# A change to a kernel

A Trainium2 kernel in Tile. Each change is traced through the code before it is run; then its result is given, and at the end why.

## The inputs

From the reference program:

~~~python
D_MODEL = 1024
BATCH = 1
SEQ = 256
DEPTH = 2
N_EVEN = (DEPTH + 1) // 2
N_ODD = DEPTH // 2
D_PLE = 256
EPS = 1e-6
CONV_GROUPS = 8
CONV_GROUP_DIM = 64
CONV_DIM = CONV_GROUPS * CONV_GROUP_DIM
CONV_WIDTH = 3
GMLP_HEADS = 8
GMLP_HEAD_DIM = 64
GMLP_DIM = GMLP_HEADS * GMLP_HEAD_DIM
GMLP_CHUNK = 128
EVEN_IN = 3 * CONV_DIM + 2 * GMLP_DIM
EVEN_MIX = CONV_DIM + GMLP_DIM
MLA_HEADS = 8
MLA_NOPE = 64
MLA_ROPE = 32
MLA_V = 64
MLA_QK = MLA_NOPE + MLA_ROPE
Q_LORA = 384
KV_LORA = 256
ROPE_THETA = 10000.0
ATTN_BLOCK = 128
MLSTM_HEADS = 4
MLSTM_QK = 64
MLSTM_V = 128
MLSTM_CHUNK = 64
ODD_IN = Q_LORA + KV_LORA + MLA_ROPE + 2 * MLSTM_HEADS * MLSTM_QK + 2 * MLSTM_HEADS * MLSTM_V + 2 * MLSTM_HEADS
ODD_MIX = MLA_HEADS * MLA_V + MLSTM_HEADS * MLSTM_V
D_FF = -(-8 * D_MODEL // (3 * 256)) * 256
DEPTH_2 = 1
N_MIXERS = 4
CONV_WIDTH_2 = 31
HGRN_EXPAND = 128
HGRN_HEADS = D_MODEL // HGRN_EXPAND
HGRN_CHUNK = 64
POOL_WINDOWS = (2, 4, 8, 16)
SB_HEADS = 16
def setup_inputs(seed=0):
    out = dict(first_inputs(seed))
    for name, value in second_inputs(seed + 1).items():
        if name != "x":
            out[name + "_2"] = value
    return out
def setup_inputs(seed=0):
    import zlib
    import numpy as np
    out = dict(_drawn_inputs(seed))
    spreads = {}
    factors = {'g_ple': 4.353,
     'ev_g_v': 3.758,
     'od_g_qa': 8.0,
     'od_g_kva': 8.0,
     'od_g_q': 8.0,
     'od_g_k': 8.0,
     'od_g_mh': 4.839,
     'ada_b_2': 5.266,
     'norm_mix_g_2': 8.0,
     'norm_ffn_g_2': 5.127,
     'conv_b_in_2': 8.0,
     'conv_b_dw_2': 8.0,
     'conv_ln_g_2': 8.0,
     'conv_ln_b_2': 8.0,
     'moe_b_rg_2': 8.0,
     'moe_b_re_2': 22.256}
    for name, (base, spread) in spreads.items():
        noise = np.random.default_rng([zlib.crc32(name.encode()), seed]).standard_normal(out[name].shape)
        drawn = base * np.exp(spread * noise) if base else spread * noise
        out[name] = __import__('jax').numpy.asarray(drawn.astype(out[name].dtype))
    for name, factor in factors.items():
        out[name] = (out[name] * factor).astype(out[name].dtype)
    return out
~~~

## The kernel

This version passes the check below. Parts that the changes do not touch are left out, as marked.

~~~python
import math
from contextlib import ExitStack
import concourse.bass as bass
import concourse.tile as tile
from concourse import mybir
from concourse._compat import with_exitstack
F32 = mybir.dt.float32
F32R = mybir.dt.float32r
BF16 = mybir.dt.bfloat16
I32 = mybir.dt.int32
AF = mybir.ActivationFunctionType
ALU = mybir.AluOpType
# ... lines 13 to 15 left out
D = 1024
DFF = 2816
EPS = 1e-6
NEG = -1e30
NEXP = 32
def row_bcast(ap, n, parts=128):
    return bass.AP(tensor=ap.tensor, offset=ap.offset, ap=[[0, parts], [1, n]])
@with_exitstack
def kernel_body(ctx, tc, A, out, stop=None):
    nc = tc.nc
    V, S, T, G, SP = nc.vector, nc.scalar, nc.tensor, nc.gpsimd, nc.sync
    ctx.enter_context(tc.manual_schedule())
    const = ctx.enter_context(tc.tile_pool(name="const", bufs=1))
    small = ctx.enter_context(tc.tile_pool(name="small", bufs=2))
# ... lines 30 to 36 stand in the diff
    def psum(tag):
        return ps.tile([128, 512], F32, name=tag, tag=tag, bufs={"mm": 4, "tp": 2, "aux": 2}[tag])
    def act(o, i, f, scale=1.0, bias=0.0, accum_out=None):
        if accum_out is None:
            return S.activation(o, i, f, bias=bias, scale=scale)
        return S.activation(o, i, f, bias=bias, scale=scale, accum_out=accum_out)
    def tt(o, a, b, op, e=None):
        return (e or V).tensor_tensor(o, a, b, op=op)
    def ts(o, a, s1, s2, op0, op1=None, e=None):
        if op1 is None:
            return (e or V).tensor_scalar(o, a, s1, None, op0=op0)
        return (e or V).tensor_scalar(o, a, s1, s2, op0=op0, op1=op1)
    def stt(o, a, s, b, op0, op1, accum_out=None):
        if accum_out is None:
            return V.scalar_tensor_tensor(o, a, s, b, op0=op0, op1=op1)
        return V.scalar_tensor_tensor(o, a, s, b, op0=op0, op1=op1, accum_out=accum_out)
# ... lines 53 to 58 stand in the diff
    pumping = [False]
    def pump(force=False):
        if pumping[0]:
            return
        pumping[0] = True
        while fills and (force or fills[0][0] <= count[0]):
            fills.pop(0)[1]()
        pumping[0] = False
    def fill(gap, fn):
        due = max(count[0], last_due[0]) + gap
        last_due[0] = due
        fills.append((due, fn))
    def flush():
        pump(force=True)
        last_due[0] = count[0]
    def mm(o, lhsT, rhs, start, stop_):
# ... lines 75 to 80 stand in the diff
        mm(o, x[0], w[1], False, False)
# ... lines 82 to 118 stand in the diff
    ident = const.tile([128, 128], F32, name="ident")
    G.memset(ident, 1.0)
    G.affine_select(out=ident, in_=ident, pattern=[[1, 128]], compare_op=ALU.is_equal, fill=0.0,
                    base=0, channel_multiplier=-1)
    mhalf = const.tile([128, 32], F32, name="mhalf")
    G.memset(mhalf, -0.5)
    upper = const.tile([128, 128], F32, name="upper")
    G.memset(upper, 1.0)
    G.affine_select(out=upper, in_=upper, pattern=[[1, 128]], compare_op=ALU.is_ge, fill=0.0,
                    base=0, channel_multiplier=-1)
    supper = const.tile([128, 128], F32, name="supper")
    G.memset(supper, 1.0)
    G.affine_select(out=supper, in_=supper, pattern=[[1, 128]], compare_op=ALU.is_gt, fill=0.0,
                    base=0, channel_multiplier=-1)
    cmask = const.tile([128, 256], F32, name="cmask")
    G.memset(cmask, 0.0)
    G.affine_select(out=cmask[:, 128:], in_=cmask[:, 128:], pattern=[[-1, 128]], compare_op=ALU.is_ge,
                    fill=NEG, base=0, channel_multiplier=1)
    ones = const.tile([128, 128], F32, name="ones")
    G.memset(ones, 1.0)
    col, ncol = col_plan()
    vc = const.tile([128, ncol], F32, name="vc")
    S.dma_start(vc, A["cols"])
    pos_i = const.tile([128, 2], I32, name="pos_i")
    S.dma_start(pos_i, A["pos"])
    rowp, nrow = row_plan()
    rows = const.tile([128, nrow], F32, name="rows")
    G.dma_start(rows, row_bcast(A["rows"], nrow))
# ... lines 147 to 150 left out
    l0 = ws_stack.enter_context(tc.tile_pool(name="l0", bufs=1))
# ... lines 152 to 154 left out
    def t512(name, pool, bufs=2):
# ... lines 156 to 160 left out
    G.dma_start(wsT, A["wsT"])
    gv_row = l0.tile([128, 512], F32, name="gv_row")
    G.dma_start(gv_row, row_bcast(A["g_v"], 512))
    ada_row = dram.tile([1, 6 * D], F32, name="ada_row")
    rstd = [None, None]
    junk = const.tile([128, D], BF16, name="junk")
    def power(o, i, n):
        G.tensor_tensor(o, i, mhalf[:, :n], op=ALU.pow)
    def norm_stat(h, want_half=False):
        ss = small.tile([128, 1], F32, name="ss", tag=f"ss{h}")
        act(junk, X[:, h, :], AF.Square, accum_out=ss)
        ms = small.tile([128, 1], F32, name="ms", tag=f"ms{h}")
        ts(ms, ss, 1.0 / D, EPS, MUL, ADD)
# ... lines 174 to 180 stand in the diff
            k = 4 * g + i
            act(dst[:, i, :], src[:, i, :], AF.Identity, scale=sc[:, k:k + 1],
                bias=0.0 if bi is None else bi[:, k:k + 1])
    def x_split(h, g, gcol, src, bi=None):
        xf = small.tile([128, 4, 128], F32, name="xf", tag="xf")
        affine(xf, src, g, vc[:, gcol:gcol + 8] if isinstance(gcol, int) else gcol, bi)
        sl = slice(4 * g, 4 * g + 4)
        V.tensor_copy(xTh[:, h, sl, :], xf)
        tt(xTl[:, h, sl, :], xf, xTh[:, h, sl, :].bitcast(F32), SUB)
    def x_transpose(h, g, gcol):
        tp = psum("tp").rearrange("p (k t) -> p k t", k=4)
        for i in range(4):
            k = 4 * g + i
            T.transpose(tp[:, i, :], X[:, h, k * 128:(k + 1) * 128], ident)
# ... lines 195 to 217 stand in the diff
        if by_half:
            blocks = [nxt(), nxt()]
            for h in range(2):
                pt = psum("mm")
                half_chunk(pt, n, h, blocks)
                evac(h, pt[:, :n])
            return
        pts = [psum("mm"), psum("mm")]
        for bi in range(2):
            b = nxt()
            for h in range(2):
                half_chunk(pts[h], n, h, [b], k0s=(4 * bi,), first=bi == 0, last=bi == 1)
                if bi == 1:
                    evac(h, pts[h][:, :n])
    def split_t(dst_hi, dst_lo, tp):
        act(dst_hi, tp, AF.Copy)
        tt(dst_lo, tp, dst_hi.bitcast(F32), SUB)
    def resid(h, n, pt):
        sl = X[:, h, n * 512:(n + 1) * 512]
        tt(sl, sl, pt, ADD)
    def x0_split(h, g):
        SP.dma_start(x0T[h, g], A["xT"][:, h, 4 * g:4 * g + 4, :])
        gcol = col["g_mix"] + 4 * g
        xf = small.tile([128, 4, 128], F32, name="xf", tag="xf")
        for i in range(4):
            ts(xf[:, i, :], x0T[h, g][:, i, :], vc[:, gcol + i:gcol + i + 1], None, MUL)
        sl = slice(4 * g, 4 * g + 4)
# ... lines 245 to 254 stand in the diff
        norm_stat(h)
    cact = const.tile([128, 8], F32, name="cact")
    def rope_tables():
        lp = small
        posf = lp.tile([128, 2], F32, name="posf", bufs=1)
        V.tensor_copy(posf, pos_i)
        invf = lp.tile([128, 16], F32, name="invf", bufs=1)
        for j in range(16):
            V.memset(invf[:, j:j + 1], float(bass_f32(10000.0 ** (-2.0 * j / 32))))
        ang = lp.tile([128, 2, 16], F32, name="ang", bufs=1)
        for h in range(2):
            ts(ang[:, h, :], invf, posf[:, h:h + 1], None, MUL)
        for q, shift in enumerate((0.25, 0.0)):
            kk = lp.tile([128, 2, 16], F32, name="kk", bufs=1, tag=f"kk{q}")
            ts(kk, ang, 1.0 / (2 * math.pi), shift, MUL, ADD)
            ts(kk, kk, 12582912.0, -12582912.0, ADD, ADD)
            rr = lp.tile([128, 2, 16], F32, name="rr", bufs=1, tag=f"rr{q}")
            stt(rr, kk, -6.28125, ang, MUL, ADD)
            c2 = float(bass_f32(2 * math.pi - 6.28125, 12))
            stt(rr, kk, -c2, rr, MUL, ADD)
            stt(rr, kk, -(2 * math.pi - 6.28125 - c2), rr, MUL, ADD)
            if q == 0:
                ts(rr, rr, math.pi / 2, None, ADD)
            ts(rr, rr, 3.1415925, -3.1415925, MIN, MAX)
            act(kk, rr, AF.Sin)
            for h in range(2):
                for w_, gn in enumerate((row("gq_pe"), row("gk_pe"))):
                    V_dst = rope[:, h, w_, q]
                    if q == 0:
                        tt(V_dst, gn.rearrange("p (a f) -> p a f", a=2),
                           kk[:, h:h + 1, :].to_broadcast([128, 2, 16]), MUL)
                    else:
                        stt(V_dst[:, 0:1, :], gn[:, 16:32].rearrange("p (a f) -> p a f", a=1), -1.0,
                            kk[:, h:h + 1, :], MUL, MUL)
                        tt(V_dst[:, 1:2, :], gn[:, 0:16].rearrange("p (a f) -> p a f", a=1),
                           kk[:, h:h + 1, :], MUL)
    rope = const.tile([128, 2, 2, 2, 2, 16], F32, name="rope")
    gqk = const.tile([96, 1], F32, name="gqk")
# ... lines 293 to 331 stand in the diff
            ada_steps.append((j, half))
    mx = l0
    vn = [None, None]
    gu = [None, None]
    cs = [None, None]
    zc = [None, None]
    bs = [None, None]
    zcT = mx.tile([128, 4, 258], F32, name="zcT")
    V.memset(zcT[:, :, 0:2], 0.0)
    cv = mx.tile([128, 4, 256], F32, name="cv")
    def ev_v(h, pt):
        v_ = t512("gv", mx)
        act(v_, pt, AF.Gelu_apprx_tanh, scale=rstd[h][:, 0:1])
# ... lines 345 to 348 left out
        ts(st, st, 1.0 / 64, EPS, MUL, ADD)
# ... lines 350 to 354 left out
    def ev_u(h, pt):
        u_ = t512("gu", mx)
        act(u_, pt, AF.Gelu_apprx_tanh, scale=rstd[h][:, 0:1])
        gu[h] = u_
    yb = [None, None]
    def spatial(h):
        pt = psum("aux")
# ... lines 362 to 371 left out
    def y_transpose(h, src, k0):
        t_ = psum("tp").rearrange("p (k t) -> p k t", k=4)
        for i in range(4):
            T.transpose(t_[:, i, :], src[:, i * 128:(i + 1) * 128], ident)
        split_t(yTh[:, h, k0:k0 + 4, :], yTl[:, h, k0:k0 + 4, :], t_)
    def ev_c(h, pt):
        cs[h] = t512("cs", mx)
        act(cs[h], pt, AF.Identity, scale=rstd[h][:, 0:1])
    def ev_x(h, pt):
        zc[h] = cs[h]
        stt(zc[h], pt, rstd[h][:, 0:1], cs[h], MUL, MUL)
        def tr():
            t_ = psum("tp").rearrange("p (k t) -> p k t", k=4)
            for i in range(4):
                T.transpose(t_[:, i, :], zc[h][:, i * 128:(i + 1) * 128], ident)
            act(zcT[:, :, 2 + 128 * h:130 + 128 * h], t_, AF.Copy)
            if h == 1:
                c0 = col["ev_w_conv"]
                for k in range(4):
                    ts(cv[:, k, :], zcT[:, k, 0:256], vc[:, c0 + k:c0 + k + 1], None, MUL)
                    for j in (1, 2):
                        stt(cv[:, k, :], zcT[:, k, j:j + 256], vc[:, c0 + 4 * j + k:c0 + 4 * j + k + 1],
                            cv[:, k, :], MUL, ADD)
        fill(8, tr)
    def ev_b(h, pt):
        bs[h] = t512("bs", mx)
        act(bs[h], pt, AF.Identity, scale=rstd[h][:, 0:1])
        def tr():
            t_ = psum("tp").rearrange("p (k t) -> p k t", k=4)
            for i in range(4):
                T.transpose(t_[:, i, :], bs[h][:, i * 128:(i + 1) * 128], ident)
            ya = cv[:, :, 128 * h:128 * h + 128]
            tt(ya, t_, ya, MUL)
            act(yTh[:, h, 0:4, :], ya, AF.Copy)
            tt(yTl[:, h, 0:4, :], ya, yTh[:, h, 0:4, :].bitcast(F32), SUB)
        fill(6, tr)
    dense(512, ev_v)
    dense(512, ev_u)
    for h in range(2):
        fill(12, lambda h=h: spatial(h))
    for h in range(2):
        fill(12, lambda h=h: y_transpose(h, yb[h], 4))
    dense(512, ev_c)
    dense(512, ev_x)
    dense(512, ev_b)
    def yw(h, k):
        return yTh[:, h, k, :], yTl[:, h, k, :]
    def out_proj(korder, gcol, yw, want_half=False):
        pts = {}
        for n in range(2):
            b = nxt()
            for h in range(2):
                pts[n, h] = psum("mm")
                half_chunk(pts[n, h], 512, h, [b], x_of=yw, k0s=(korder[0],), nks=(4,), last=False)
        b2 = [nxt(), nxt()]
        flush()
        for h in range(2):
            for n in range(2):
                half_chunk(pts[n, h], 512, h, [b2[n]], x_of=yw, k0s=(korder[1],), nks=(4,), first=False)
                resid(h, n, pts[n, h])
            boundary(h, gcol, want_half)
    out_proj((4, 0), col["g_ffn"], yw)
    def ffn_ple(l, end, mid=None):
        fs = ExitStack()
        ap_ = fs.enter_context(tc.tile_pool(name=f"ffn{l}", bufs=1, reuse_waits="tile"))
# ... lines 437 to 439 left out
        def a_transpose(h, src, k0, nk):
            t_ = psum("tp").rearrange("p (k t) -> p k t", k=4)
            for i in range(nk):
                T.transpose(t_[:, i, :], src[:, i * 128:(i + 1) * 128], ident)
            split_t(aTh[:, h, k0:k0 + nk, :], aTl[:, h, k0:k0 + nk, :], t_[:, :nk, :])
        def ev_gate(h, pt):
            n = pt.shape[1]
            at[h] = t512("at", ap_, 3)
            act(at[h][:, :n], pt, AF.Silu, scale=rstd[h][:, 0:1])
        def ev_up(j, h, pt):
            n = pt.shape[1]
            a_ = at[h]
            stt(a_[:, :n], pt, rstd[h][:, 0:1], a_[:, :n], MUL, MUL)
            fill(8, lambda: a_transpose(h, a_, 4 * j, n // 128))
        for j in range(FULL):
# ... lines 455 to 461 stand in the diff
            ev_up(FULL, h, pt[:, 256:512])
        dense(512, ev_both)
        pT = ap_.tile([128, 2, 2, 128], F32, name="pT", tag="at", bufs=3)
        SP.dma_start(pT, A["pT"][:, l])
        pTh = ap_.tile([128, 2, 2, 128], F32R, name="pTh", tag="at", bufs=3)
        pTl = ap_.tile([128, 2, 2, 128], F32R, name="pTl", tag="at", bufs=3)
        fill(24, lambda: split_t(pTh, pTl, pT))
        def aw(h, k):
            return aTh[:, h, k, :], aTl[:, h, k, :]
        gcol = col["g_ple"] + 8 * l
        for n in range(2):
            pts = [psum("mm"), psum("mm")]
            for bi in range(4):
                b = nxt()
                for h in range(2):
                    half_chunk(pts[h], 512, h, [b], x_of=aw, k0s=(DOWN_K[bi][0],), nks=(DOWN_K[bi][1],),
                               first=bi == 0, last=False)
            b2 = [nxt(), nxt()]
            for h in range(2):
                half_chunk(pts[h], 512, h, b2, x_of=aw, k0s=(DOWN_K[4][0], DOWN_K[5][0]), nks=(4, 4),
                           first=False)
                resid(h, n, pts[h])
                if n == 1:
                    boundary(h, gcol, want_half=True)
        ppt = ap_.tile([128, 2, D], F32, name="pp", tag="aTl")
        pp = [ppt[:, h, :] for h in range(2)]
        b = nxt()
        if mid is not None:
            mid()
        for n in range(2):
            for h in range(2):
# ... lines 493 to 511 stand in the diff
        for h in range(2):
            SP.dma_start(out[0, h * 128:(h + 1) * 128, :], X[:, h, :])
        ps_stack.close()
        dense_stack.close()
    ws_stack.close()
    if stop == "mix0":
        return dump()
    ffn_ple(0, lambda h: boundary(h, col["g_mix"] + 8, want_half=True))
    if stop == "ple0":
        return dump()
    def mixer1():
        mst = ExitStack()
        mp = mst.enter_context(tc.tile_pool(name="l1", bufs=1, reuse_waits="tile"))
        gmh = mp.tile([128, 512], F32, name="gmh")
        G.dma_start(gmh, row_bcast(A["g_mh"], 512))
# ... lines 527 to 534 left out
        za, ql, kp, mqk, kn, vv, qs, kk, mv, mo = ([None, None] for _ in range(10))
# ... lines 536 to 541 left out
        def sumsq(o, i, n):
            j_ = small.tile([128, 384], BF16, name="junk1", tag="junk1", bufs=1)
            stt(j_[:, :n], i, 1.0, i, MUL, MUL, accum_out=o)
        def lat_t(h, src, n, gcol, dh, dl):
            t_ = psum("tp").rearrange("p (k t) -> p k t", k=4)
            for i in range(n):
                T.transpose(t_[:, i, :], src[:, i * 128:(i + 1) * 128], ident)
            xf = small.tile([128, 4, 128], F32, name="xf", tag="xf")
            for i in range(n):
                act(xf[:, i, :], t_[:, i, :], AF.Identity, scale=vc[:, gcol + i:gcol + i + 1])
            V.tensor_copy(dh, xf[:, :n, :])
            tt(dl, xf[:, :n, :], dh.bitcast(F32), SUB)
        def ev_a(h, pt):
            za[h] = b2(f"za{h}")
            act(za[h][:, :296], pt, AF.Identity, scale=rstd[h][:, 0:1])
# ... lines 557 to 562 left out
            fill(8, lambda: lat_t(h, za[h], 2, col["od_g_kva"], kvh[:, h], kvl[:, h]))
        def rope_apply(o, src, w_, h, nh):
            def b(q, i=None):
                t_ = rope[:, h, w_, q]
                if i is None:
                    return t_.rearrange("p a f -> p (a f)")[:, None, :].to_broadcast([128, nh, 32])
                return t_[:, i:i + 1, :].to_broadcast([128, nh, 16])
            m_ = small.tile([128, 8, 32], F32, name="ropem", tag="ropem", bufs=1)
            tt(m_[:, :nh, 0:16], src[:, :, 16:32], b(1, 0), MUL)
            tt(m_[:, :nh, 16:32], src[:, :, 0:16], b(1, 1), MUL)
            tt(o, src, b(0), MUL)
            tt(o, o, m_[:, :nh, :], ADD)
        def ev_b(h, pt):
            ql[h] = b2(f"ql{h}")
            act(ql[h][:, :384], pt, AF.Identity, scale=rstd[h][:, 0:1])
            sumsq(stat[h][:, 2:3], ql[h][:, 0:384], 384)
            for j, n in enumerate((256, 32, 384)):
                ts(stat[h][:, j:j + 1], stat[h][:, j:j + 1], 1.0 / n, EPS, MUL, ADD)
# ... lines 581 to 583 left out
            ts(kp_[:, 0, :], za[h][:, 256:288], rq[h][:, 1:2], None, MUL)
            kp[h] = small.tile([128, 1, 32], F32, name="kp", tag=f"kp{h}", bufs=1)
            rope_apply(kp[h], kp_, 1, h, 1)
            fill(8, lambda: lat_t(h, ql[h], 3, col["od_g_qa"], qlh[h], qll[h]))
            if h == 1:
                gates()
        W = [None, None]
        mstat = {}
        def gates():
            f = gz[:, :, 4:8]
            af = small.tile([128, 2, 4], F32, name="af", bufs=1)
            ts(af, f, -1.0, None, MUL)
            tt(af, af, f, MAX)
            act(af, af, AF.Exp, scale=-1.0)
            ts(af, af, 1.0, None, ADD)
            act(af, af, AF.Ln)
            lf = small.tile([128, 2, 4], F32, name="lf", bufs=1)
            stt(lf, f, 0.0, af, MIN, SUB)
            fill(8, lambda: gates2(lf))
            for h in range(2):
                fill(10, lambda h=h: arow(h))
        def gates2(lf):
            pt = psum("aux")
            T.matmul(pt[:, 0:4], upper, lf[:, 0, :], start=True, stop=True)
            T.matmul(pt[:, 4:8], upper, lf[:, 1, :], start=True, stop=False)
            T.matmul(pt[:, 4:8], ones, lf[:, 0, :], start=False, stop=True)
            F_ = small.tile([128, 2, 4], F32, name="Fcum", bufs=1)
            V.tensor_copy(F_, pt[:, 0:8].rearrange("p (h a) -> p h a", h=2))
            a_ = small.tile([128, 2, 4], F32, name="a_", bufs=1)
            tt(a_, gz[:, :, 0:4], F_, SUB)
            mstat["F"], mstat["a"] = F_, a_
        def arow(h):
            t_ = psum("tp").rearrange("p (k t) -> p k t", k=4)
            for i in range(4):
                T.transpose(t_[:, i, :], mstat["a"][:, h, i:i + 1].to_broadcast([128, 128]), ident)
            cm = cmask[:, 128:256][:, None, :]
            if h == 0:
                W[0] = [b2("w0a", (128, 2, 128)), b2("w0b", (128, 2, 128))]
                W[1] = [b2("w1a", (128, 2, 256)), b2("w1b", (128, 2, 256))]
                for j in range(2):
                    tt(W[0][j], t_[:, 2 * j:2 * j + 2, :], cm.to_broadcast([128, 2, 128]), ADD)
                    V.tensor_copy(W[1][j][:, :, 0:128], t_[:, 2 * j:2 * j + 2, :])
# ... lines 626 to 629 left out
            for j, w_ in enumerate(W[h]):
                red(M_[:, 2 * j:2 * j + 2], w_, MAX)
            ts(M_, M_, 0.0, None, MAX)
            em = small.tile([128, 4], F32, name="em", tag=f"em{h}", bufs=1)
            tt(em, M_, mstat["F"][:, h, :], ADD)
            ts(M_, M_, -1.0, None, MUL)
            act(em, em, AF.Exp, scale=-1.0)
            mstat["em", h] = em
            for i in range(4):
                w_ = W[h][i // 2][:, i % 2, :]
                act(w_, w_, AF.Exp, bias=M_[:, i:i + 1])
        def ev_c(h, pt):
            mqk[h] = b2(f"mqk{h}")
            act(mqk[h], pt, AF.Identity, scale=rstd[h][:, 0:1])
            def tr():
                t_ = psum("tp").rearrange("p (k t) -> p k t", k=4)
                for i in range(4):
                    T.transpose(t_[:, i, :], mqk[h][:, i * 128:(i + 1) * 128], ident)
                act(mT[:, :, h * 128:(h + 1) * 128], t_, AF.Copy)
            fill(8, tr)
        def norm8(src, n, name):
            sq = b2("sq8", (128, 8, n))
            tt(sq, src, src, MUL)
            st = small.tile([128, 8], F32, name="st8", tag="st8" + name)
            red(st, sq, ADD)
            ts(st, st, 1.0 / n, EPS, MUL, ADD)
# ... lines 656 to 658 left out
        def head_t(h, src, g, dst, scale=None):
            t_ = psum("tp").rearrange("p (k t) -> p k t", k=4)
            for i in range(4):
                T.transpose(t_[0:96, i, :], src[:, 4 * g + i, :], ident)
            if scale is None:
                act(dst, t_[0:96], AF.Copy)
            else:
                act(dst, t_[0:96], AF.Identity, scale=scale)
        def do_k(h):
            r8 = norm8(kn[h], 64, f"k{h}")
            kk[h] = b3(f"kk{h}")
            tt(kk[h][:, :, 0:64], kn[h], r8, MUL)
            V.tensor_copy(kk[h][:, :, 64:96], kp[h].to_broadcast([128, 8, 32]))
            for g in range(2):
                fill(8 - 4 * g, lambda g=g: head_t(h, kk[h], g, kT[:, 4 * g:4 * g + 4, h * 128:(h + 1) * 128]))
        def do_q(h):
# ... lines 675 to 679 left out
            qr = b2("qr", (128, 8, 32))
            rope_apply(qr, qp, 0, h, 8)
            V.tensor_copy(qp, qr)
            for g in range(2):
                fill(8 - 4 * g, lambda g=g: head_t(h, qs[h], g, qT[h][:, 4 * g:4 * g + 4, :], gqk))
        def ev_v(h, pt):
            mv[h] = b2(f"mv{h}")
            act(mv[h], pt, AF.Identity, scale=rstd[h][:, 0:1])
# ... lines 688 to 694 stand in the diff
        for h in range(2):
            kn[h], vv[h] = b2(f"kn{h}", (128, 8, 64)), b2(f"vv{h}", (128, 8, 64))
            for n in range(2):
# ... lines 698 to 704 stand in the diff
            do_k(h)
        b = [nxt(), nxt()]
        for h in range(2):
            qs[h] = b3(f"qs{h}")
            for n in range(2):
                pt = psum("mm")
                half_chunk(pt, 384, h, [b[n]], x_of=lambda h, k: (qlh[h][:, k, :], qll[h][:, k, :]),
                           k0s=(0,), nks=(3,))
                act(qs[h][:, 4 * n:4 * n + 4, :], pt[:, :384].rearrange("p (a d) -> p a d", a=4),
                    AF.Identity, scale=rq[h][:, 2:3])
# ... lines 715 to 719 left out
        def s1(g):
            h, hd, n = banks[g]
            w_ = 128 * (h + 1)
            pt = psum("aux").rearrange("p (a k) -> p a k", a=n)
            for i in range(n):
                T.matmul(pt[:, i, :], qT[h][:, hd + i, :], kT[:, hd + i, 0:w_], start=True, stop=True)
            P[g] = b2("P", (128, n, w_))
            m_ = cmask[:, 256 - w_:256] if h else cmask[:, 128:256]
            stt(P[g], pt, qk_scale, m_[:, None, :].to_broadcast([128, n, w_]), MUL, ADD)
            mx_ = small.tile([128, 4], F32, name="mx_", tag="mx_")
            red(mx_[:, :n], P[g], MAX)
            ts(mx_[:, :n], mx_[:, :n], -1.0, None, MUL)
# ... lines 732 to 734 left out
        def s2(g):
            t_ = psum("tp").rearrange("p (k t) -> p k t", k=4)
            pf = P[g].rearrange("p a k -> p (a k)")
            for i in range(4):
                T.transpose(t_[:, i, :], pf[:, i * 128:(i + 1) * 128], ident)
            PT[g] = b2("PT", (128, 4, 128))
            act(PT[g], t_, AF.Copy)
        def s3(g):
            h, hd, n = banks[g]
            if hd == 0:
                pvt[h] = psum("mm")
            nk = h + 1
            for i in range(n):
                for k in range(nk):
                    T.matmul(pvt[h][:, (hd + i) * 64:(hd + i + 1) * 64], PT[g][:, i * nk + k, :],
                             vv[k][:, hd + i, :], start=k == 0, stop=k == nk - 1)
        def s4(h):
            V.reciprocal(rsum[h], rsum[h])
# ... lines 753 to 755 left out
        def y_tr(h, src, k0):
            t_ = psum("tp").rearrange("p (k t) -> p k t", k=4)
            for i in range(4):
                T.transpose(t_[:, i, :], src[:, i * 128:(i + 1) * 128], ident)
            split_t(xTh[:, h, k0:k0 + 4, :], xTl[:, h, k0:k0 + 4, :], t_)
        mbanks = [(0, 0), (0, 1), (1, 0), (1, 1)]
        den = [small.tile([128, 4], F32, name="den", tag=f"den{h}", bufs=1) for h in range(2)]
        def m1(g):
            h, s_ = mbanks[g]
            w_ = 128 * (h + 1)
            pt = psum("aux")[:, :2 * w_].rearrange("p (a k) -> p a k", a=2)
            for a in range(2):
                T.matmul(pt[:, a, :], mT[64 * s_:64 * s_ + 64, a, h * 128:(h + 1) * 128],
                         mT[64 * s_:64 * s_ + 64, 2 + a, 0:w_], start=True, stop=True)
            wt = W[h][s_]
            stt(wt, pt, 64 ** -0.5, wt, MUL, MUL)
            red(den[h][:, 2 * s_:2 * s_ + 2], wt, ADD)
            sw[g] = wt
        def m2(g):
            h, s_ = mbanks[g]
            n = 2 * (h + 1)
            t_ = psum("tp").rearrange("p (k t) -> p k t", k=4)
            sf = sw[g].rearrange("p a k -> p (a k)")
            for i in range(n):
                T.transpose(t_[:, i, :], sf[:, i * 128:(i + 1) * 128], ident)
            swT[g] = b2("swT", (128, n, 128))
            act(swT[g], t_[:, :n, :], AF.Copy)
        def m3(g):
            h, s_ = mbanks[g]
            if s_ == 0:
                pvt["m", h] = psum("mm")
            nk = h + 1
            for a in range(2):
                hd = 2 * a + s_
                for k in range(nk):
                    T.matmul(pvt["m", h][:, hd * 128:(hd + 1) * 128], swT[g][:, a * nk + k, :],
                             mv[k][:, hd * 128:(hd + 1) * 128], start=k == 0, stop=k == nk - 1)
        def m4(h):
            d_ = den[h]
            nd = small.tile([128, 4], F32, name="nd", tag="nd")
            ts(nd, d_, -1.0, None, MUL)
            tt(nd, nd, d_, MAX)
            tt(nd, nd, mstat["em", h], MAX)
            V.reciprocal(nd, nd)
            hm = b2("hm", (128, 4, 128))
            for a in range(2):
                tt(hm[:, 2 * a:2 * a + 2, :], pvt["m", h][:, 256 * a:256 * a + 256].rearrange("p (s d) -> p s d", s=2),
                   nd.rearrange("p (s a) -> p a s", s=2)[:, a, :][:, :, None].to_broadcast([128, 2, 128]), MUL)
            sq = b2("sqm", (128, 4, 128))
            tt(sq, hm, hm, MUL)
            st = small.tile([128, 4], F32, name="stm", tag="stm")
            red(st, sq, ADD)
# ... lines 808 to 821 stand in the diff
        steps += [(m1, 0), (s2, 0), (m1, 1), (s2, 1), (s3, 0), (m2, 0), (s1, 2), (s3, 1), (m2, 1), (s1, 3),
                  (s2, 2), (s4, 0), (m1, 2), (s1, 4), (s2, 3), (s3, 2), (m3, 0), (m1, 3), (s1, 5), (m3, 1),
                  (s2, 4), (s3, 3), (m2, 2), (m4, 0), (s2, 5), (s3, 4), (m3, 2), (m2, 3), (s3, 5), (s4, 1),
                  (m3, 3), (m4, 1)]
        for f, g in steps:
            fill(4, lambda f=f, g=g: f(g))
        dense(512, ev_v)
        dense(512, ev_o)
# ... lines 830 to 832 left out
        for h in range(2):
            m5(h)
            fill(6, lambda h=h: y_tr(h, mstat["y", h], 4))
# ... lines 836 to 841 left out
    def conv_boundary(h):
        norm_stat(h)
        conv_in[h] = diag_rstd(h)
        if h == 0:
            fill(16, lambda: conv_x(0, 0))
            fill(4, lambda: conv_x(0, 1))
    def conv_x(h, g):
        tp = psum("tp").rearrange("p (k t) -> p k t", k=4)
        x_scaled_t(tp, h, g, conv_in[h])
        x_split(h, g, conv_g, tp, bi=modc[:, 0:8])
    conv_g = const.tile([128, 8], F32, name="conv_g")
    moe_g = const.tile([128, 8], F32, name="moe_g")
    def mod_gains():
        c0, c1 = col["norm_mix_g_2"], col["norm_ffn_g_2"]
        stt(conv_g, modc[:, 8:16], 1.0, vc[:, c0:c0 + 8], ADD, MUL)
        stt(moe_g, modc[:, 32:40], 1.0, vc[:, c1:c1 + 8], ADD, MUL)
# ... lines 858 to 861 left out
    cp = cstk.enter_context(tc.tile_pool(name="conv", bufs=1, reuse_waits="tile"))
    yc = cp.tile([128, 8, 256], F32, name="yc")
    g1row = cp.tile([128, D], F32, name="g1row")
    G.dma_start(g1row, row_bcast(ada_row[0:1, 2 * D:3 * D], D))
    wcv = cp.tile([128, 256], F32, name="wcv")
    G.dma_start(wcv, A["w_conv"])
    wsh = wcv.rearrange("p (m n) -> p m n", m=8)
    onesd = cp.tile([128, 128], F32, name="onesd")
    G.memset(onesd, 1.0 / D)
    mu = psum("aux")
    eye = cp.tile([128, 32], F32, name="eye")
    red(eye, ident.rearrange("p (j c) -> p c j", j=4), ADD)
    UW = 288
    def conv_mm(pt, w, c0, h):
        if h is None:
            o, hs = pt.rearrange("p (h t) -> p h t", h=2), slice(0, 2)
# ... lines 878 to 885 stand in the diff
        tt(taps[m], wsh[:, m, :, None].to_broadcast([128, 32, 32]),
           eye[:, None, :].to_broadcast([128, 32, 32]), MUL, e=G)
    def conv_u(m, pt):
        cb = col["conv_b_in_2"]
        sg = cp.tile([128, 256], F32, name="sg", tag="sg", bufs=2)
        act(sg, pt[:, 256:512], AF.Sigmoid, bias=vc[:, cb + 8 + m:cb + 9 + m])
        q, i = divmod(m, 2)
        if i == 0:
            upair[q] = cp.tile([128, 2, UW], F32, name="u", tag="u", bufs=2)
            G.memset(upair[q][:, :, 0:30], 0.0)
            G.memset(upair[q][:, :, 286:UW], 0.0)
        u = upair[q]
        stt(u[:, i, 30:286], pt[:, 0:256], vc[:, cb + m:cb + m + 1], sg, ADD, MUL)
# ... lines 899 to 901 left out
        G.dma_start(ud.rearrange("m c s -> c m s"), u)
        u4[q] = cp.tile([128, 8, 284], F32, name="u4", tag="u4", bufs=2)
        for j in range(4):
            G.dma_start(u4[q][32 * j:32 * j + 32],
                        bass.AP(tensor=ud.tensor, offset=ud.offset + j,
                                ap=[[UW, 32], [32 * UW, 8], [1, 284]]))
    def conv_pe(m):
        pt = psum("mm")
# ... lines 910 to 913 left out
        c0 = col["conv_b_dw_2"]
        act(yc[:, m, :], pt[:, 0:256], AF.Identity, bias=vc[:, c0 + m:c0 + m + 1])
# ... lines 916 to 918 left out
    p01 = [psum("mm"), psum("mm")]
# ... lines 920 to 929 left out
    def conv_in_proj(m):
        w = nxt()
        pt = psum("mm")
# ... lines 933 to 948 left out
    ss_c = psum("aux")
    sq = [None, None]
    for q in range(2):
        ms = slice(4 * q, 4 * q + 4)
        tt(yc[:, ms, :], yc[:, ms, :], mu[:, None, 0:256].to_broadcast([128, 4, 256]), SUB)
        sq[q] = cp.tile([128, 4, 256], F32, name="sq", tag="u4", bufs=2)
        act(sq[q], yc[:, ms, :], AF.Square)
    for h in range(2):
        for m in range(8):
            T.matmul(ss_c[:, h:h + 1], sq[m // 4][:, m % 4, h * 128:(h + 1) * 128], ones[:, 0:1],
                     start=m == 0, stop=m == 7)
    lv = small.tile([128, 2], F32, name="lv", bufs=1)
    ts(lv, ss_c[:, 0:2], 1.0 / D, EPS, MUL, ADD)
    lr = small.tile([128, 2], F32, name="lr", bufs=1)
    power(lr, lv, 2)
    rb = psum("tp")
    for h in range(2):
        T.transpose(rb[:, h * 128:(h + 1) * 128], lr[:, h:h + 1].to_broadcast([128, 128]), ident)
    cg, cb = col["conv_ln_g_2"], col["conv_ln_b_2"]
    for m in range(8):
        y = yc[:, m, :]
        tt(y, y, rb[:, 0:256], MUL)
        act(y, y, AF.Silu, scale=vc[:, cg + m:cg + m + 1], bias=vc[:, cb + m:cb + m + 1])
        y2 = y.rearrange("p (h t) -> p h t", h=2)
        act(xTh[:, :, m, :], y2, AF.Copy)
        tt(xTl[:, :, m, :], y2, xTh[:, :, m, :].bitcast(F32), SUB)
    moe_dg = [None, None]
    for n in range(2):
        def ev_co(h, pt, n=n):
# ... lines 978 to 980 left out
            if n == 1:
                norm_stat(h)
                moe_dg[h] = diag_rstd(h)
        dense(512, ev_co, by_half=n == 1)
# ... lines 985 to 987 left out
    dense_stack.close()
    ps_stack.close()
    moe = ctx.enter_context(tc.tile_pool(name="moe", bufs=1, reuse_waits="tile"))
    wring = ctx.enter_context(tc.tile_pool(name="wring", bufs=10, side="right", reuse_waits="tile"))
    psm = ctx.enter_context(tc.tile_pool(name="psm", bufs=1, space=PSUM))
    def pbank(tag):
        return psm.tile([128, 512], F32, name=tag, tag=tag, bufs={"acc": 4, "gu": 2, "w": 2}[tag])
    wcount = [0]
    def wload(e, b):
        q = wcount[0] % 14
        wcount[0] += 1
        if q < 4:
            t_ = ring.tile([128, 2048], F32, name="raw", tag="raw")
        else:
            t_ = wring.tile([128, 2048], F32, name="wr", tag="wr")
        SP.dma_start(t_, A["moe"][e, b])
        return t_
    g2row = moe.tile([128, D], F32, name="g2row")
    ACTQ = G
    ACTQ.dma_start(g2row, row_bcast(ada_row[0:1, 5 * D:6 * D], D))
    frow = moe.tile([128, D], F32, name="frow")
    ACTQ.dma_start(frow, row_bcast(A["final_g"], D))
    rtp = ExitStack()
    rt = rtp.enter_context(tc.tile_pool(name="route", bufs=1, reuse_waits="tile"))
# ... lines 1012 to 1014 left out
    for h in range(2):
        h2T = moe.tile([128, 8, 128], F32, name="h2T", tag="ye", bufs=2)
        for g in range(2):
            tp = pbank("w").rearrange("p (k t) -> p k t", k=4)
            x_scaled_t(tp, h, g, moe_dg[h])
            affine(h2T[:, 4 * g:4 * g + 4, :], tp, g, moe_g, modc[:, 24:32])
# ... lines 1021 to 1027 left out
    G.iota(iota_i, pattern=[[1, 64]], base=0, channel_multiplier=0)
    iota64 = rtile("iota64", 64, pool=moe)
    V.tensor_copy(iota64, iota_i)
    iom = rtile("iom", 32)
    ts(iom, iota64[:, 0:32], -64.0, None, ADD)
# ... lines 1033 to 1046 left out
    tt(eg, lg[:, :, 0:4], vg[:, :, None].to_broadcast([128, 2, 4]), SUB)
# ... lines 1048 to 1054 left out
    ts(on, og, -1.0, -NEG, ADD, MUL)
# ... lines 1056 to 1058 left out
    stt(em2, o1, 2 * NEG, em2, MUL, ADD)
    o2, v2 = first_of(em2, 32, "2")
    p2_ = rtile("p2_", 2)
    tt(p2_, v2, v1, SUB)
    act(p2_, p2_, AF.Exp)
    p1_ = rtile("p1_", 2)
    ts(p1_, p2_, 1.0, None, ADD)
    tt(p1_, p1_, sg_, MUL)
    V.reciprocal(p1_, p1_)
# ... lines 1068 to 1077 left out
    T.matmul(rp[:, 32:64], ones, asg[:, 0, :], start=False, stop=True)
    T.matmul(rp[:, 64:96], ones, asg[:, 0, :], start=True, stop=False)
    T.matmul(rp[:, 64:96], ones, asg[:, 1, :], start=False, stop=True)
    rank = rtile("rank", 2, 32, pool=moe)
    ts(rank, rp[:, 0:64].rearrange("p (h e) -> p h e", h=2), 1.0, None, ADD)
    tt(rank, rank, asg, MUL)
    ts(rank, rank, -1.0, None, ADD)
    more = rtile("more", 32, pool=moe)
    cnt = rtile("cnt", 32)
    V.tensor_copy(cnt, rp[:, 64:96])
    ts(more, cnt, 64.0, None, ALU.is_gt)
    for lim in (128.0, 192.0):
        stt(more, cnt, lim, more, ALU.is_gt, ADD)
    upto = rtile("upto", 32, pool=moe)
    V.tensor_tensor_scan(upto, ones[:, 0:32], more, 0.0, op0=MUL, op1=ADD)
    before = rtile("before", 32, pool=moe)
    tt(before, upto, more, SUB)
    nblk = moe.tile([1, 1], I32, name="nblk")
    V.tensor_copy(nblk, upto[0:1, 31:32])
# ... lines 1097 to 1138 left out
        py = [pbank("w"), pbank("w")]
# ... lines 1140 to 1152 left out
    acc = {(h, c): pbank("acc") for h in range(2) for c in range(2)}
# ... lines 1154 to 1212 left out
        t_ = moe.tile([128, 512], F32, name="mo_t", tag="hid", bufs=2)
# ... lines 1214 to 1232 left out
        for c0, n in spans:
# ... lines 1234 to 1239 left out
        for k0, nk in K8:
# ... lines 1241 to 1248 left out
    for k0, nk in K8:
# ... lines 1250 to 1276 left out
def lay_out(I):
# ... lines 1278 to 1280 left out
    dense = np.zeros((len(plan), 128, 2048), f4)
    for i, (nk, parts) in enumerate(plan):
# ... lines 1283 to 1337 left out
~~~

## The check

Each version is built for the chip and then run in the instruction-level simulator with its race detector on. The run must end, and the outputs must be finite and agree with the reference within bounds. A version can fail by a data race, a semaphore race, a deadlock, NaN or inf, wrong values, a read of memory that it has not written, or a refusal by the build. The simulator fills memory that was never written with NaN and refuses most reads of bytes that still belong to an earlier tile. Tile gives a tile its slot at its first write; tiles of one tag take their slots in the order in which the code first writes them, while other ready work may be reordered; a deadlock over slots is found when the kernel is built.

## Change 1, to the kernel above

~~~diff
--- before.py
+++ after.py
@@ -30,7 +30,7 @@
     xp = ctx.enter_context(tc.tile_pool(name="xp", bufs=1))
     ring = ctx.enter_context(tc.tile_pool(name="ring", bufs=4))
     dense_stack = ExitStack()
-    split = dense_stack.enter_context(tc.tile_pool(name="split", bufs=4, side="right"))
+    split = dense_stack.enter_context(tc.tile_pool(name="split", bufs=8, side="right"))
     dram = ctx.enter_context(tc.tile_pool(name="scratch", bufs=1, space=DRAM))
     ps_stack = ExitStack()
     ps = ps_stack.enter_context(tc.tile_pool(name="ps", bufs=1, space=PSUM))
@@ -53,6 +53,7 @@
     def red(o, i, op):
         return V.tensor_reduce(o, i, op=op, axis=AX.X)
     MUL, ADD, SUB, MAX, MIN = ALU.mult, ALU.add, ALU.subtract, ALU.max, ALU.min
+    BG_EVERY = 12
     count = [0]
     last_due = [0]
     fills = []
@@ -75,6 +76,8 @@
         T.matmul(o, lhsT, rhs, start=start, stop=stop_)
         if not pumping[0]:
             count[0] += 1
+            if background and count[0] >= quiet[0] and count[0] % BG_EVERY == 0:
+                background.pop(0)()
             pump()
     def mm3(o, x, w, start, stop_):
         mm(o, x[0], w[0], start, False)
@@ -82,37 +85,53 @@
         mm(o, x[1], w[0], False, stop_)
     seq = [(nk, sum(p_[4] for p_ in parts)) for nk, parts in weight_plan()]
     ADA_FROM = 16
-    LOOK = 2
-    done = {}
-    pos = [0, 0]
+    halves = []
+    first_half = []
+    for i, (nk, n) in enumerate(seq):
+        first_half.append(len(halves))
+        per = {512: 2, 296: 2, 384: 2, 1024: 1, 256: 4}[n]
+        halves += [(i, k0, min(per, nk - k0)) for k0 in range(0, nk, per)]
+    AHEAD = 4
+    raws, ready = {}, {}
+    at_ = [0, 0]
+    quiet = [0]
+    background = []
+    ada_raw = {}
     ada_steps = []
-    def prep(pieces=1, between=()):
-        i = pos[0]
-        pos[0] += 1
-        nk, n = seq[i]
+    def prep(between=None):
+        j = at_[0]
+        at_[0] += 1
+        i, k0, nk = halves[j]
+        n = seq[i][1]
+        if k0 == 0:
+            raws[0] = ring.tile([128, 2048], F32, name="raw", tag="raw")
+            pieces = 2 if between else 1
+            f = seq[i][0] * n
+            for q in range(pieces):
+                c = slice(q * f // pieces, (q + 1) * f // pieces)
+                SP.dma_start(raws[0][:, c], A["dense"][i, :, c])
+            if i >= ADA_FROM and (i - ADA_FROM) * 2 % 7 < 2 and ada_steps:
+                ada_load(*ada_steps.pop(0))
+        hi = split.tile([128, 1024], F32R, name="hi", tag="hi")
+        lo = split.tile([128, 1024], F32R, name="lo", tag="lo")
         f = nk * n
-        raw = ring.tile([128, 2048], F32, name="raw", tag="raw")
-        hi = split.tile([128, 2048], F32R, name="hi", tag="hi")
-        lo = split.tile([128, 2048], F32R, name="lo", tag="lo")
-        for j in range(pieces):
-            c = slice(j * f // pieces, (j + 1) * f // pieces)
-            SP.dma_start(raw[:, c], A["dense"][i, :, c])
-            act(hi[:, c], raw[:, c], AF.Copy)
-            tt(lo[:, c], raw[:, c], hi[:, c].bitcast(F32), SUB)
-            if j < len(between):
-                between[j]()
-        done[i] = tuple(t[:, :f].rearrange("p (k n) -> p k n", n=n) for t in (hi, lo))
-        if i >= ADA_FROM and (i - ADA_FROM) * 2 % 7 < 2:
-            if ada_raw:
-                ada_step(*next(iter(ada_raw)))
-            if ada_steps:
-                ada_load(*ada_steps.pop(0))
+        src = raws[0][:, k0 * n:k0 * n + f]
+        act(hi[:, :f], src, AF.Copy)
+        tt(lo[:, :f], src, hi[:, :f].bitcast(F32), SUB)
+        for k in range(nk):
+            ready[i, k0 + k] = j, hi[:, k * n:(k + 1) * n], lo[:, k * n:(k + 1) * n]
+    def need(i, k):
+        while (i, k) not in ready:
+            prep()
+        j, hi, lo = ready[i, k]
+        if count[0] >= quiet[0]:
+            while at_[0] <= min(j + AHEAD, len(halves) - 1):
+                prep()
+        return hi, lo
     def nxt():
-        i = pos[1]
-        pos[1] += 1
-        while pos[0] <= min(i + LOOK, len(seq) - 1):
-            prep()
-        return done.pop(i)
+        i = at_[1]
+        at_[1] += 1
+        return lambda k: need(i, k)
     X = xp.tile([128, 2, D], F32, name="X")
     xTh = xp.tile([128, 2, 8, 128], F32R, name="xTh")
     xTl = xp.tile([128, 2, 8, 128], F32R, name="xTl")
@@ -174,7 +193,7 @@
         rs = small.tile([128, 2], F32, name="rs", tag=f"rs{h}")
         power(rs[:, 0:1], ms, 1)
         if want_half:
-            ts(rs[:, 1:2], rs[:, 0:1], 0.5, None, MUL)
+            tt(rs[:, 1:2], rs[:, 0:1], mhalf[:, 0:1], MUL, e=G)
         rstd[h] = rs
     def affine(dst, src, g, sc, bi=None):
         for i in range(4):
@@ -195,23 +214,26 @@
         x_split(h, g, gcol, tp)
     def diag_rstd(h):
         dg = small.tile([128, 128], F32, name="dg", tag=f"dg{h}", bufs=1)
-        ts(dg, ident, rstd[h][:, 0:1], None, MUL)
+        ts(dg, ident, rstd[h][:, 0:1], None, MUL, e=G)
         return dg
     def x_scaled_t(tp, h, g, dg):
         for i in range(4):
             k = 4 * g + i
             T.matmul(tp[:, i, :], X[:, h, k * 128:(k + 1) * 128], dg, start=True, stop=True)
-    def boundary(h, gcol, want_half=False, gap=10):
-        norm_stat(h, want_half)
-        last_due[0] = max(last_due[0], count[0])
+    QUIET = 30
+    def boundary(h, gcol, want_half=False, gap=8):
+        quiet[0] = count[0] + QUIET
+        last_due[0] = count[0]
         fill(gap, lambda: x_transpose(h, 0, gcol))
-        fill(4, lambda: x_transpose(h, 1, gcol))
+        fill(3, lambda: x_transpose(h, 1, gcol))
+        fill(2, lambda: norm_stat(h, want_half))
     def xw(h, k):
         return xTh[:, h, k, :], xTl[:, h, k, :]
     def half_chunk(pt, n, h, blocks, x_of=xw, k0s=(0, 4), nks=(4, 4), first=True, last=True):
-        for bi, (hi, lo) in enumerate(blocks):
+        for bi, w in enumerate(blocks):
             for kk in range(nks[bi]):
-                mm3(pt[:, :n], x_of(h, k0s[bi] + kk), (hi[:, kk, :n], lo[:, kk, :n]),
+                hi, lo = w(kk)
+                mm3(pt[:, :n], x_of(h, k0s[bi] + kk), (hi[:, :n], lo[:, :n]),
                     first and bi == 0 and kk == 0,
                     last and bi == len(blocks) - 1 and kk == nks[bi] - 1)
     def dense(n, evac, by_half=False):
@@ -245,10 +267,13 @@
         V.tensor_copy(xTh[:, h, sl, :], xf)
         tt(xTl[:, h, sl, :], xf, xTh[:, h, sl, :].bitcast(F32), SUB)
     x0_split(0, 0)
-    prep(4, (lambda: None, lambda: x0_split(1, 0)))
+    prep(True)
+    x0_split(1, 0)
+    prep()
     x0_split(0, 1)
     x0_split(1, 1)
-    prep(2)
+    prep()
+    prep()
     for h in range(2):
         SP.dma_start(X[:, h, :], A["x"][0, h * 128:(h + 1) * 128, :])
     for h in range(2):
@@ -293,39 +318,36 @@
     tt(gqk, vc[0:96, col["g_q"]:col["g_q"] + 1], vc[0:96, col["g_k"]:col["g_k"] + 1], MUL)
     tt(wsT, wsT, upper[:, None, :].to_broadcast([128, 8, 128]), MUL)
     ada_acc = {}
-    ada_raw = {}
     def ada_load(j, half):
         raw = ring.tile([128, 2048], F32, name="raw", tag="raw")
-        ada_raw[j, half] = raw.rearrange("p (k n) -> p k n", n=512)
+        rv = raw.rearrange("p (k n) -> p k n", n=512)
         SP.dma_start(raw, A["ada"][2 * j + half])
-    def ada_step(j, half):
-        rv = ada_raw.pop((j, half))
-        if half == 0:
+        for kk in range(4):
+            background.append(lambda kk=kk: ada_mac(j, 4 * half + kk, rv[:, kk, :]))
+    def ada_mac(j, k, w_):
+        if k == 0:
             ada_acc[j] = small.tile([128, 512], F32, name="ada_acc", tag="ada_acc", bufs=1)
-        acc = ada_acc[j]
-        for kk in range(4):
-            k = 4 * half + kk
-            if k == 0:
-                ts(acc, rv[:, 0, :], cact[:, 0:1], None, MUL)
-            else:
-                stt(acc, rv[:, kk, :], cact[:, k:k + 1], acc, MUL, ADD)
-        if half == 1:
+            ts(ada_acc[j], w_, cact[:, 0:1], None, MUL)
+        else:
+            stt(ada_acc[j], w_, cact[:, k:k + 1], ada_acc[j], MUL, ADD)
+        if k == 7:
             br = small.tile([1, 512], F32, name="ada_b", tag="ada_b", bufs=1)
             G.dma_start(br, A["ada_b"][0:1, 512 * j:512 * (j + 1)])
-            def finish():
-                pt = psum("aux")
-                T.matmul(pt[0:1, :], ones[:, 0:1], acc, start=True, stop=True)
-                tt(br, pt[0:1, :], br, ADD)
-                if j // 2 in (2, 5):
-                    G.dma_start(ada_row[0:1, 512 * j:512 * (j + 1)], br)
-                else:
-                    fill(12, columns)
-            def columns():
-                pt = psum("aux")
-                for i in range(4):
-                    T.matmul(pt[:, i:i + 1], br[0:1, i * 128:(i + 1) * 128], ones[0:1, 0:1], start=True, stop=True)
-                V.tensor_copy(modc[:, 4 * j:4 * j + 4], pt[:, 0:4])
-            fill(40, finish)
+            background.insert(0, lambda: None)
+            background.insert(1, lambda: ada_sum(j, br))
+    def ada_sum(j, br):
+        pt = psum("aux")
+        T.matmul(pt[0:1, :], ones[:, 0:1], ada_acc[j], start=True, stop=True)
+        tt(br, pt[0:1, :], br, ADD)
+        if j // 2 in (2, 5):
+            G.dma_start(ada_row[0:1, 512 * j:512 * (j + 1)], br)
+        else:
+            background.insert(0, lambda: ada_columns(j, br))
+    def ada_columns(j, br):
+        pt = psum("aux")
+        for i in range(4):
+            T.matmul(pt[:, i:i + 1], br[0:1, i * 128:(i + 1) * 128], ones[0:1, 0:1], start=True, stop=True)
+        V.tensor_copy(modc[:, 4 * j:4 * j + 4], pt[:, 0:4])
     modc = const.tile([128, 48], F32, name="modc")
     for j in range(12):
         for half in range(2):
@@ -455,7 +477,7 @@
             if l == 0 and j == 1:
                 act(cact, vc[:, col["c"]:col["c"] + 8], AF.Silu)
                 rope_tables()
-            dense(512, ev_gate)
+            dense(512, ev_gate, by_half=j == 0)
             dense(512, lambda h, pt, j=j: ev_up(j, h, pt))
         def ev_both(h, pt):
             ev_gate(h, pt[:, 0:256])
@@ -493,19 +515,19 @@
                 pt = psum("mm")
                 for kk in range(2):
                     mm3(pt, (pTh[:, h, kk, :], pTl[:, h, kk, :]),
-                        tuple(t_[:, kk, n * 512:(n + 1) * 512] for t_ in b), kk == 0, kk == 1)
-                act(pp[h][:, n * 512:(n + 1) * 512], pt, AF.Copy, scale=0.5)
+                        tuple(t_[:, n * 512:(n + 1) * 512] for t_ in b(kk)), kk == 0, kk == 1)
+                act(pp[h][:, n * 512:(n + 1) * 512], pt, AF.Copy, scale=-0.5)
         flush()
         for n in range(2):
             def ev_ple(h, pt, n=n):
                 tg = t512("at", ap_, 3)
                 act(tg, pt, AF.Tanh, scale=rstd[h][:, 1:2])
-                stt(tg, tg, 1.0, pp[h][:, n * 512:(n + 1) * 512], ADD, MUL)
+                stt(tg, tg, -1.0, pp[h][:, n * 512:(n + 1) * 512], ADD, MUL)
                 sl = X[:, h, n * 512:(n + 1) * 512]
                 tt(sl, sl, tg, ADD)
                 if n == 1:
                     end(h)
-            dense(512, ev_ple, by_half=n == 1)
+            dense(512, ev_ple, by_half=True)
         fs.close()
     def dump():
         flush()
@@ -688,7 +710,7 @@
         def ev_o(h, pt):
             mo[h] = b2(f"mo{h}")
             act(mo[h], pt, AF.Tanh, scale=rstd[h][:, 1:2])
-        dense(296, ev_a)
+        dense(296, ev_a, by_half=True)
         dense(384, ev_b)
         dense(512, ev_c)
         b = nxt()
@@ -698,7 +720,7 @@
                 pt = psum("mm")
                 for k in range(2):
                     mm3(pt, (kvh[:, h, k, :], kvl[:, h, k, :]),
-                        tuple(t_[:, k, n * 512:(n + 1) * 512] for t_ in b), k == 0, k == 1)
+                        tuple(t_[:, n * 512:(n + 1) * 512] for t_ in b(k)), k == 0, k == 1)
                 pv = pt.rearrange("p (a d) -> p a d", a=4)
                 act(kn[h][:, 4 * n:4 * n + 4, :], pv[:, :, 0:64], AF.Identity, scale=rq[h][:, 0:1])
                 act(vv[h][:, 4 * n:4 * n + 4, :], pv[:, :, 64:128], AF.Identity, scale=rq[h][:, 0:1])
@@ -808,14 +830,14 @@
             ts(st, st, 1.0 / 128, EPS, MUL, ADD)
             r4 = small.tile([128, 4], F32, name="r4", tag="r4")
             power(r4, st, 4)
-            ts(r4, r4, 0.5, None, MUL)
+            ts(r4, r4, -0.5, None, MUL)
             tt(hm, hm, r4[:, :, None].to_broadcast([128, 4, 128]), MUL)
             hf = hm.rearrange("p a d -> p (a d)")
             tt(hf, hf, gmh, MUL)
             mstat["y", h] = hf
         def m5(h):
             hf = mstat["y", h]
-            stt(hf, mo[h], 1.0, hf, ADD, MUL)
+            stt(hf, mo[h], -1.0, hf, ADD, MUL)
         steps = []
         for g in range(2):
             steps += [(s1, g)]
@@ -878,8 +900,9 @@
         else:
             o, hs = pt[:, h * 128:(h + 1) * 128], h
         for k in range(8):
+            wk = w(k)
             for i, (w_, x_) in enumerate(((0, xTh), (0, xTl), (1, xTh))):
-                mm(o, w[w_][:, k, c0:c0 + 128], x_[:, hs, k, :], k == 0 and i == 0, k == 7 and i == 2)
+                mm(o, wk[w_][:, c0:c0 + 128], x_[:, hs, k, :], k == 0 and i == 0, k == 7 and i == 2)
     u4, taps, upair = {}, {}, {}
     def conv_taps_w(m):
         taps[m] = cp.tile([128, 32, 32], F32, name="taps", tag="taps", bufs=4)
~~~

### Trace

**Step 1. The hunks in order.**
- `split` goes to `bufs=8`; its tiles shrink to `[128, 1024]` (tags `hi`, `lo`).
- `BG_EVERY = 12`; `mm` pops one `background` entry when `count[0]` is a multiple of 12 and at least `quiet[0]`.
- `prep`/`nxt` now work on half blocks: `halves`, `ready`, `need`, `AHEAD = 4`. Ada loads move into `prep`, in the tag `raw`.
- `norm_stat` and `diag_rstd` put one operation each on GpSimd; the half factor becomes -0.5.
- `boundary` sets `quiet[0]` and queues `norm_stat` as a fill; `half_chunk` calls `w(kk)`.
- The start-up preps are reordered.
- `ada_step` becomes `ada_mac`, `ada_sum` and `ada_columns`, run from `background`; they touch `cact`, `ada_acc`, `ada_b`, `aux` and `modc`.
- Some `dense` calls gain `by_half`; signs flip in `pp`, `ev_ple`, `r4` and `m5`; `conv_mm` uses `wk = w(k)`.

**Step 2. Space.** One `hi` slot was 2048 × 4 bytes in four copies, 32 KiB. It is now 1024 × 4 bytes in eight copies, also 32 KiB. `lo` is the same, so there is no growth. The largest half for each `n` is 512×2, 1024×1 or 256×4, which is 1024 columns; 384×2 is 768 and 296×2 is 592. Each fits its tile.

**Step 3. Do reused weight halves outlive their slots?** With `by_half`, halves 0 to 3 are read for h=0 and again for h=1. At half 3, `need` preps up to 3 + 4 = 7, so halves 0 to 7 are live in eight slots. The h=1 pass goes back to half 0 with `at_[0]` at 8, so nothing more is prepped until half 4 is needed. `out_proj`'s `b2`, the last two down blocks and the q blocks also span four halves. The suspicion closes at `bufs=8`. The `p01` loop is left out and is not judged.

**Step 4. Signs.** `mhalf` is filled by `G.memset(mhalf, -0.5)`, so `rs[:, 1:2]` is -rstd/2 and the tanh becomes -t. In `ev_ple`, (-t - 1) × (-0.5 p) = 0.5 (1 + t) p. In `m5`, (-t - 1) × (-0.5 y) = 0.5 (1 + t) y. Both agree with the old forms. The GpSimd operands `rs`, `ident` and `mhalf` all lie in SBUF. The Trainium skill's PSUM page bars GpSimd from PSUM, so on that count the placement is legal.

**Step 5. `norm_stat` as a fill.** It is queued after the two transposes, so `rstd[h]` is rebound later than before. After `out_proj`, boundary(0) and boundary(1) come 24 matmuls apart. Their fills have gaps 8, 3 and 2, so the second set is due by c+13, where c is the count at boundary(1). `ev_gate(0, ...)` now follows h=0's 24 matmuls because of `by_half=j == 0`, at c+24. Both `rstd` are fresh by then. This explains the added `by_half` flags.

**Step 6. Block numbers.** The even mixer takes five `dense(512)` calls of two blocks each, i=0 to 9. `out_proj` takes two blocks and then `b2`, i=10 to 13. In `ffn_ple(0, ...)`, j=0 takes gate 14, 15 and up 16, 17; j=1 starts at block 18. With `ADA_FROM = 16`, the test `(i - ADA_FROM) * 2 % 7 < 2` holds first at i=16, then at i=20 and i=23.

**Step 7. When is the first ada block loaded?** In `out_proj`'s last loop, h=0 reads blocks 12 and 13 before boundary(0). `need` of 13's second half preps four ahead, through the second half of 15. From boundary(0) on, `quiet` stops look-ahead, and boundary(1) extends it to c+30.

Gate j=0 runs h=0 over c to c+24, then h=1 over c+24 to c+48. At c+30, h=1 is at k=2 of block 14. `need` passes `count[0] >= quiet[0]`, and j + 4 is the second half of block 16. So `prep` opens block 16 with `k0 == 0`, `ada_steps` is non-empty, and `ada_load(0, 0)` runs. It appends four `ada_mac` entries, k=0 to 3.

**Step 8. When do those entries run?** Counts run from c+30 to c+96 by the end of up j=0: 18 matmuls remain in gate, and blocks 16 and 17 give 48. Those 66 matmuls include at least five multiples of 12, whatever c is. Each pops one entry, so all four macs are emitted before c+96. The first is `ts(ada_acc[j], w_, cact[:, 0:1], None, MUL)`; the others are `stt` with `cact[:, k:k + 1]`.

**Step 9. Who writes `cact` before that?** The tile is made by `cact = const.tile([128, 8], F32, name="cact")`. The only printed write is `act(cact, vc[:, col["c"]:col["c"] + 8], AF.Silu)`, under `if l == 0 and j == 1:`. It is reached after j=0's two `dense` calls, at c+96.

The old code was in time. `ada_step` for the first block ran only when `prep` reached i=20. With `LOOK = 2` that came at `nxt()` for block 18, inside j=1's gate `dense`, just after the `act`. The new queue starts the arithmetic about 60 matmuls earlier, and no printed line moves the `act`. A read emitted before the write gets no edge from that later writer, so the reads of `cact` find a tile that has no data.

**Step 10. Remaining places.** Ring: an ada tile can stay live across a quiet stretch. Near the PLE of layer 0, about two ada tiles are live with one raw in four slots; since slots come from a free pool, that fits. `ada_acc` has one copy, but `background.insert(1, ...)` puts `ada_sum` ahead of the next j's macs, so order holds. The last load, i=97, has about 14 pops before the next quiet stretch, enough for its six entries. `ada_sum` fills its own `aux` tile and V reads it at once, so no cycle forms there.

**Step 11. Weighing.** Slots, signs and quiet timing hold on the printed lines. The fault is the early read of `cact` by the first four macs. It does not depend on a schedule, because it lies in emission order. It would surface as a read of unwritten memory. The forecast is a failure by that read.

Verdict before the run: it reads memory that it has not written, or goes out of bounds (chance of passing: 6 in 100).

### Result

The version read memory that it had not written, or went out of bounds.

~~~text
RuntimeError: Attempt to read data for sbuf tensor cact_186 (id: 47) accessed memory that's uninitialized
~~~

## Trying a fix

Step 9 found this fault: the message's tensor `cact_186` is the `cact` tile, read by the `ada_mac` entries of block 16. The repair must write `cact` before gate j=0, whose preps load that block; there the Silu write still sits beside the gate's Silu.

~~~diff
--- before.py
+++ after.py
@@ -475,6 +475,7 @@
             fill(8, lambda: a_transpose(h, a_, 4 * j, n // 128))
         for j in range(FULL):
+            if l == 0 and j == 0:
+                act(cact, vc[:, col["c"]:col["c"] + 8], AF.Silu)
             if l == 0 and j == 1:
-                act(cact, vc[:, col["c"]:col["c"] + 8], AF.Silu)
                 rope_tables()
             dense(512, ev_gate, by_half=j == 0)
~~~

Before gate j=0 the highest half that look-ahead can reach is the second half of block 15, so no ada load and no mac precedes the moved write. Its input `vc` is loaded at start-up, and no tile is added. The remaining risk is a second fault hidden behind the first: a ring slot held by unemitted macs, or a column of `modc` finished too late. The counts in step 10 speak against both. Chance of passing: 80 in 100.

The patched version passed the check.

The run confirms that writing `cact` before gate j=0 removes the early read; it was not run on a chip. The patch cures the fault: the first macs now come after the Silu write. It gives up no part of the change and keeps `ADA_FROM = 16`; the only order it adds is the one the macs need, behind the write of `cact`. Only the Silu's place in the code moves, while `rope_tables()` stays at j=1. The try's "must" is too strict: any place in the code ahead of the first pop after c+30 would also put the write before the macs. The run tested all hunks together, so none is proven alone.

## Why change 1 failed

The rule that decides is emission order: a read emitted before its tile's first write gets no edge from that write and finds no data. It comes from the order of the code, not from a schedule.

Before the change, `ada_step` first ran at `prep` of block 20, which `nxt()` for block 18 calls, after the `act`.

By that order, a chip would multiply by whatever bytes lie in `cact` for those four macs, so the first `modc` values could be wrong: inferred, not run.

The trace in hindsight. The forecast was right. Steps 7 to 9 decided it, and the recount agrees: 29 + 4 = 33 lies in block 16, 18 + 48 = 66 counts remain, and the write is reached at c+96. Two side remarks are false, and neither touches the verdict. Step 1 says that the ada loads move into `prep`, but the old `prep` already called `ada_load`, which already took a `raw` tile; what moved out of `prep` is the arithmetic. Step 5 says that the fresh `rstd` explains the added `by_half` flags, but without `by_half` the call `ev_gate(0, ...)` would come at c+36, later than c+24, so `rstd` would be fresh without the flag as well.

Step 10 rested partly on estimates: "about two ada tiles are live" and "about 14 pops" depend on the left-out `DOWN_K` and block counts. The patched version keeps `ADA_FROM = 16` and passed, so the outcome that step 10 expected, no deadlock over slots and no late `modc`, holds in the check, though the two numbers themselves were not measured. The pass also bears out the slots, signs and quiet timing. Step 3 left the `p01` loop unjudged; that passed too. The trace named no second fault, and none showed.

To carry over. When deferred work is moved to a queue driven by a matmul count, count the earliest pop and compare it with the emission of every operand's first write, here `cact`. A start threshold such as `ADA_FROM` that was safe because the consumer ran one load later may not be safe for the queue.
